# A change to a kernel

A Trainium2 kernel in Tile for eight cores. Each change is traced through the code before it is run; then its result is given, and at the end why.

## The inputs

From the reference program:

~~~python
D_MODEL = 1024
BATCH = 1
SEQ = 512
DEPTH = 1
N_META = 16
HGRN_DK = 128
HGRN_HEADS = D_MODEL // HGRN_DK
HGRN_DV = D_MODEL // HGRN_HEADS
HGRN_WIDTH = HGRN_HEADS * HGRN_DK
CHUNK = 64
POOL_WINDOWS = (2, 4, 8, 16)
POOL_GROUPS = len(POOL_WINDOWS)
POOL_GROUP_DIM = 128
POOL_WIDTH = POOL_GROUPS * POOL_GROUP_DIM
D_FF = -(-8 * D_MODEL // (3 * 256)) * 256
EPS = 1e-6
SPLIT_SIZES = (HGRN_WIDTH, HGRN_WIDTH, HGRN_HEADS * HGRN_DV, HGRN_HEADS * HGRN_DV,
               POOL_WIDTH, D_MODEL, D_MODEL)
SPLIT_POINTS = tuple(int(v) for v in np.cumsum(SPLIT_SIZES)[:-1])
IN_WIDTH = int(sum(SPLIT_SIZES))
kernel_name = "hgrn2_pool_gated_hybrid"
_drawn_inputs = setup_float32
def setup_float32(seed: int = 0) -> dict:
    key = jax.random.key(0)
    ks = jax.random.split(key, 17)
    f32 = jnp.float32
    def w(k, shape, fan_in):
        return jax.random.normal(k, shape, f32) * (fan_in ** -0.5)
    def gain(k, shape):
        return 1.0 + 0.02 * jax.random.normal(k, shape, f32)
    return {
        "x": jax.random.normal(ks[0], (BATCH, SEQ, D_MODEL), f32),
        "meta_tokens": jax.random.normal(ks[1], (N_META, D_MODEL), f32),
        "norm_mix_g": gain(ks[2], (DEPTH, D_MODEL)),
        "w_in": w(ks[3], (DEPTH, D_MODEL, IN_WIDTH), D_MODEL),
        "lb_raw": 0.5 * jax.random.normal(ks[4], (DEPTH + 1, HGRN_WIDTH), f32),
        "hgrn_norm_g": gain(ks[5], (DEPTH, HGRN_DV)),
        "pool_w": w(ks[6], (DEPTH, POOL_GROUPS, POOL_GROUP_DIM, POOL_GROUP_DIM), POOL_GROUP_DIM),
        "pool_scale": gain(ks[7], (DEPTH, POOL_WIDTH)),
        "w_branch_a": w(ks[8], (DEPTH, HGRN_HEADS * HGRN_DV, D_MODEL), HGRN_HEADS * HGRN_DV),
        "w_branch_b": w(ks[9], (DEPTH, POOL_WIDTH, D_MODEL), POOL_WIDTH),
        "w_out": w(ks[10], (DEPTH, D_MODEL, D_MODEL), D_MODEL),
        "norm_ffn_g": gain(ks[11], (DEPTH, D_MODEL)),
        "w_ffn_gate": w(ks[12], (DEPTH, D_MODEL, D_FF), D_MODEL),
        "w_ffn_up": w(ks[13], (DEPTH, D_MODEL, D_FF), D_MODEL),
        "w_ffn_down": w(ks[14], (DEPTH, D_FF, D_MODEL), D_FF),
        "norm_final_g": gain(ks[15], (D_MODEL,)),
    }
def setup_float32(seed=0):
    import zlib
    import numpy as np
    out = dict(_drawn_inputs(seed))
    spreads = {}
    factors = {'meta_tokens': 2.872,
     'norm_mix_g': 4.128,
     'lb_raw': 3.059,
     'hgrn_norm_g': 23.577,
     'pool_scale': 22.086,
     'norm_ffn_g': 15.952,
     'norm_final_g': 8.171}
    for name, (base, spread) in spreads.items():
        noise = np.random.default_rng([zlib.crc32(name.encode()), seed]).standard_normal(out[name].shape)
        drawn = base * np.exp(spread * noise) if base else spread * noise
        out[name] = __import__('jax').numpy.asarray(drawn.astype(out[name].dtype))
    for name, factor in factors.items():
        out[name] = (out[name] * factor).astype(out[name].dtype)
    return out
def setup_inputs():
    return {k: jnp.asarray(v).astype(jnp.bfloat16) for k, v in setup_float32(0).items()}
~~~

## The kernel

This version passes the check below.

~~~python
import contextlib
import numpy as np
import concourse.bass as bass
from concourse import mybir
ACT = mybir.ActivationFunctionType
ALU = mybir.AluOpType
BF = mybir.dt.bfloat16
F32 = mybir.dt.float32
U8 = mybir.dt.uint8
GROUPS = [list(range(8))]
EPS = 1e-6
WINDOWS = (2, 4, 8, 16)
LEVELS = (1, 2, 4, 8, 16)
OQ, OF, OI, OG, OP, OGA, OGB = 0, 1024, 2048, 3072, 4096, 4608, 5632
FF = 352
KT = (128, 128, 96)
SILU_SET, LN_SET = "silu_and_others", "natural_log_exp_and_others"
def input_shard_spec():
    ax = ("core_a", "core_b", "hbm")
    return {
        "x": (None, ax, None),
        "lb_raw": (None, ax),
        "w_ffn_gate": (None, None, ax),
        "w_ffn_up": (None, None, ax),
        "w_ffn_down": (None, ax, None),
    }
def _masks():
    s = np.arange(128) % 32
    cols = []
    t = np.arange(32)
    d = (s[:, None] == t[None, :]).astype(np.uint8)
    cols.append(d)
    for m in LEVELS:
        odd = np.array([x for x in range(32) if (x // m) % 2 == 1])
        v = ((s[:, None] // m) % 2 == 0) & ((s[:, None] // (2 * m)) == (odd[None, :] // (2 * m)))
        cols.append(v.astype(np.uint8))
    return np.concatenate(cols, axis=1)
def _bands():
    out = np.zeros((4, 128, 3, 128), np.float32)
    for g, w in enumerate(WINDOWS):
        for t in range(128):
            for j in range(w):
                if t >= j:
                    out[g, t - j, 0, t] += 1.0 / w
                else:
                    out[g, 128 + t - j, 1, t] += 1.0 / w
            out[g, t, 0, t] -= 1.0
        out[g, 0:16, 2] = out[g, 112:128, 1]
    return out.reshape(4, 128, 384)
def kernel(tc, ins, outs):
    nc = tc.nc
    import ml_dtypes
    bfn = ml_dtypes.bfloat16
    consts = {}
    consts["mask"] = nc.inline_tensor(_masks(), name="c_mask")
    consts["band"] = nc.inline_tensor(_bands().astype(bfn), name="c_band")
    r16 = np.arange(128) % 16
    r8 = np.arange(64) % 8
    consts["pair8"] = nc.inline_tensor(((r8[:, None] == r8[None, :]) / 1024.0).astype(np.float32), name="c_pair8")
    consts["pair"] = nc.inline_tensor(((r16[:, None] == r16[None, :]) / 1024.0).astype(np.float32), name="c_pair")
    with (
        tc.sbuf_pool(name="const", bufs=1) as cp,
        tc.sbuf_pool(name="w", bufs=1) as wp,
        tc.sbuf_pool(name="a", bufs=1) as ap,
        tc.psum_pool(name="ps", bufs=1) as pp,
    ):
        def sb(shape, dt, name, pool=ap, tag=None):
            return pool.tile(shape, dt, name=name, tag=tag or name)
        BUFS = {"A": 4, "B": 2, "L": 2}
        def bank(name, tag, dt=F32, cols=512):
            return pp.tile([128, cols], dt, name=name, tag=tag, bufs=BUFS[tag])
        nTh = [sb([128, 4, 576], BF, f"nT{h}") for h in range(2)]
        gr = [sb([128, 8, 64], BF, f"gr{u}") for u in range(2)]
        ybr = sb([128, 8, 64], BF, "ybr")
        yr = sb([128, 8, 64], BF, "yr")
        n2r = [sb([128, 8, 4, 64], BF, f"n2r{h}") for h in range(2)]
        rsr = sb([128, 8, 64], F32, "rsr")
        rr = [sb([128, 8, 128], BF, f"rr{i}") for i in range(3)] + [sb([128, 8, 64], BF, f"rr{i}") for i in (3, 4)]
        fr = [sb([128 if i < 3 else 64, 1024], BF, f"fr{i}") for i in range(5)]
        with contextlib.ExitStack() as stack:
            cc = stack.enter_context(tc.collective(
                replica_groups=GROUPS, sems=24,
                shared_outs=[t[:, :, 64:576] for t in nTh] + [ybr[:], yr[:], rsr[:]] + [t[:] for t in gr + n2r + rr + fr]))
            stack.enter_context(tc.manual_schedule(
                engines={mybir.EngineType.PE, mybir.EngineType.Activation, mybir.EngineType.SP, mybir.EngineType.Pool,
                         mybir.EngineType.DVE}))
            body(tc, ins, outs[0], consts, sb, bank, cp, wp, cc, nTh, gr, ybr, yr, n2r, rsr, rr, fr)
def body(tc, ins, out, consts, sb, bank, cp, wp, cc, nTh, gr, ybr, yr, n2r, rsr, rr, fr):
    nc = tc.nc
    w_in = ins["w_in"][0]
    sems = iter(cc.sems)
    def exchange(dst, src, recv, **kw):
        sem = next(sems)
        n = cc.remote_dma_broadcast_einops(dst, src, remote_sem=sem, **kw)
        cc.wait_inc(sem, n, acquire=[recv])
    xo = sb([64, 1024], BF, "xown")
    nc.sync.dma_start(out=xo[:], in_=ins["x"][0])
    pid = nc.sync.partition_id()
    wa = sb([128, 8, 1024], BF, "wa", wp)
    def load_wa(eng, k, n):
        eng.dma_start(out=wa[:, k:k + n], in_=ins["w_branch_a"][0][128 * k:128 * (k + n)].rearrange("(k p) c -> p k c", p=128))
    load_wa(nc.scalar, 0, 1)
    nc.scalar.preload_act_table_set(LN_SET)
    ident = sb([128, 128], BF, "ident", cp)
    nc.gpsimd.memset(ident[:], 0.0)
    nc.gpsimd.affine_select(out=ident[:], in_=ident[:], compare_op=ALU.not_equal, fill=1.0, base=0,
                            pattern=[[-1, 128]], channel_multiplier=1)
    gv = sb([8, 128], BF, "gv", cp)
    nc.scalar.dma_start(out=gv[:], in_=ins["norm_mix_g"][0].rearrange("(k p) -> k p", p=128))
    xf = sb([16, 1024], BF, "xfront", tag="u0")
    nc.gpsimd.dma_start(out=xf[:], in_=ins["meta_tokens"][:, :])
    lbr = sb([2, 128], BF, "lbr", cp)
    nc.gpsimd.dma_start(out=lbr[:], in_=ins["lb_raw"][:, :])
    pid_v = nc.vector.partition_id()
    def wsec(name, off, after=None):
        t = sb([128, 8, 128], BF, name, wp)
        if after is not None:
            nc.vector.tensor_copy(t[0:1, 0, 0:1], after)
        nc.sync.dma_start(
            out=t[:],
            in_=w_in[:, bass.ds(pid * 128 + off, 128)].rearrange("(k p) c -> p k c", p=128),
        )
        return t
    wf = wsec("wf", OF)
    wq = wsec("wq", OQ)
    eps = sb([128, 1], F32, "eps", cp)
    nc.vector.memset(eps[:], EPS)
    warm = sb([128, 512], BF, "warm")
    nc.vector.memset(warm[:], 0.0)
    warm_calls = []
    def keep_warm(n):
        warm_calls.append(n)
        ps_w = bank(f"ps_w{len(warm_calls)}", "L")
        for _ in range(n):
            nc.tensor.matmul(ps_w[:], lhsT=warm[:, 0:128], rhs=warm[:], start=True, stop=True)
    keep_warm(6)
    pid_t = nc.tensor.partition_id()
    ones_e = sb([128, 128], BF, "ones_e", cp)
    nc.gpsimd.memset(ones_e[:], 1.0 / 128)
    ones_d = sb([128, 128], BF, "ones_d", cp)
    nc.gpsimd.memset(ones_d[:], 1.0 / 1024)
    nc.gpsimd.memset(nTh[0][:, :, 32:48], 0.0)
    nc.gpsimd.memset(nTh[1][:, :, 32:48], 0.0)
    ss = sb([64, 4], F32, "ss")
    sqa = sb([64, 512], BF, "sqa")
    sqv = sb([64, 512], BF, "sqv")
    nc.scalar.activation(sqa[:], xo[:, 0:512], ACT.Square, scale=1.0 / 32, accum_out=ss[:, 0:1])
    nc.vector.scalar_tensor_tensor(out=sqv[:], in0=xo[:, 512:1024], scalar=1.0 / 1024, in1=xo[:, 512:1024],
                                   op0=ALU.mult, op1=ALU.mult, accum_out=ss[:, 1:2])
    nc.vector.tensor_tensor(out=ss[:, 2:3], in0=ss[:, 1:2], in1=eps[0:64, :], op=ALU.add)
    lgx = sb([64, 1], F32, "lgx")
    rsx = sb([64, 1], F32, "rsx")
    nc.scalar.activation(lgx[:], ss[:, 0:1], ACT.Ln, bias=ss[:, 2:3])
    nc.scalar.activation(rsx[:], lgx[:], ACT.Exp, scale=-0.5)
    nt = sb([64, 1024], BF, "nt", tag="u3")
    for h in range(2):
        nc.vector.tensor_scalar(nt[:, 512 * h:512 * h + 512], xo[:, 512 * h:512 * h + 512], rsx[:], None, op0=ALU.mult)
    ps_gv = bank("ps_gv", "B", BF, 1024)
    nc.tensor.transpose(ps_gv[:, 0:8], gv[:], ident[0:8, 0:8])
    g1f = sb([128, 8], F32, "g1f", cp)
    nc.vector.tensor_copy(g1f[:], ps_gv[:, 0:8])
    ns = sb([128, 2, 4, 64], BF, "ns")
    for h in range(2):
        ps_t = bank(f"ps_tx{h}", "A", BF, 1024)
        for k in range(4):
            c0 = 512 * h + 128 * k
            nc.tensor.transpose(ps_t[:, 64 * k:64 * k + 64], nt[:, c0:c0 + 128], ident[0:64, 0:64])
        for u in range(2):
            us = slice(2 * u, 2 * u + 2)
            nc.vector.tensor_tensor(
                out=ns[:, h, us], in0=ps_t[:, 128 * u:128 * u + 128].rearrange("p (k t) -> p k t", k=2),
                in1=g1f[:, 4 * h + 2 * u:4 * h + 2 * u + 2].unsqueeze(2).to_broadcast([128, 2, 64]), op=ALU.mult)
            exchange(nTh[h][:, us, 64:576].rearrange("d k (s t) -> d k s t", s=8), ns[:, h, us],
                     nTh[h][:, us, 64:576], repeat="R d k t -> S d k R t")
    wv = wsec("wv", OI, ns[0:1, 1, 3, 0:1])
    gw = sb([10, 128], BF, "gw", cp)
    nc.sync.dma_start(out=gw[0:8, :], in_=ins["norm_ffn_g"][0].rearrange("(k p) -> k p", p=128))
    nc.sync.dma_start(out=gw[8:9, :], in_=ins["pool_scale"][:, bass.ds((pid // 2) * 128, 128)])
    nc.sync.dma_start(out=gw[9:10, :], in_=ins["hgrn_norm_g"][:, :])
    mask = sb([128, 112], U8, "mask", cp)
    nc.sync.dma_start(out=mask[:], in_=consts["mask"][:, :])
    wog = wsec("wog", OG)
    wgt = sb([128, 8, 256], BF, "wgt", wp)
    nc.sync.dma_start(
        out=wgt[:], in_=w_in[:, bass.ds((pid % 2) * (OGB - OGA) + (pid // 2) * 256 + OGA, 256)].rearrange("(k p) c -> p k c", p=128))
    wpl = sb([128, 8, 128], BF, "wpl", wp)
    nc.sync.dma_start(out=wpl[:], in_=w_in[:, bass.ds((pid // 2) * 128 + OP, 128)].rearrange("(k p) c -> p k c", p=128))
    plw = sb([128, 128], BF, "plw", wp)
    nc.sync.dma_start(out=plw[:], in_=ins["pool_w"][0][bass.ds(pid // 2, 1)].rearrange("g c d -> c (g d)"))
    band = sb([128, 384], BF, "band", cp)
    nc.sync.dma_start(out=band[:], in_=consts["band"][bass.ds(pid // 2, 1)].rearrange("g s t -> s (g t)"))
    load_wa(nc.sync, 1, 3)
    load_wa(nc.sync, 4, 4)
    wb = sb([128, 4, 1024], BF, "wb", wp)
    def load_wb(h):
        nc.sync.dma_start(out=wb[:, 2 * h:2 * h + 2], in_=ins["w_branch_b"][0][256 * h:256 * h + 256].rearrange("(k p) c -> p k c", p=128))
    load_wb(0)
    load_wb(1)
    wo = sb([128, 8, 1024], BF, "wo", wp)
    def load_wo(i):
        k, n, c, w = (2 * i, 2, 0, 512) if i < 4 else (4 * (i % 2), 4, 256 * (i // 2), 256)
        nc.sync.dma_start(out=wo[:, k:k + n, c:c + w],
                          in_=ins["w_out"][0][128 * k:128 * (k + n), c:c + w].rearrange("(k p) c -> p k c", p=128))
    def gated_wo(i, by):
        k, c = (2 * i, 0) if i < 4 else (4 * (i % 2), 256 * (i // 2))
        nc.gpsimd.tensor_copy(wo[0:1, k, c:c + 1], by)
        load_wo(i)
    load_wo(0)
    load_wo(1)
    ssf = sb([16, 1], F32, "ssf")
    sqf = sb([16, 1024], BF, "sqf", tag="u1")
    nc.scalar.activation(sqf[:], xf[:], ACT.Square, scale=1.0 / 32, accum_out=ssf[:])
    lgf = sb([16, 1], F32, "lgf")
    rsf = sb([16, 1], F32, "rsf")
    nc.scalar.activation(lgf[:], ssf[:], ACT.Ln, bias=eps[0:16, :])
    nc.scalar.activation(rsf[:], lgf[:], ACT.Exp, scale=-0.5)
    nc.scalar.preload_act_table_set(SILU_SET)
    n_f = sb([16, 1024], BF, "nfront", tag="u2")
    nc.vector.tensor_scalar(n_f[:], xf[:], rsf[:], None, op0=ALU.mult)
    ps_x = bank("ps_x", "A", BF, 1024)
    for c in range(8):
        nc.tensor.transpose(ps_x[:, 64 * c:64 * c + 64], xo[:, 128 * c:128 * c + 128], ident[0:64, 0:64])
    xoT = sb([128, 512], BF, "xoT")
    nc.scalar.copy(xoT[:], ps_x[:, 0:512])
    def proj_steps(ps, w):
        def step(k):
            nc.tensor.matmul(ps[:], lhsT=w[:, k, :], rhs=nTh[k // 4][:, k % 4, 64:576], start=(k == 0), stop=(k == 7))
        return [lambda k=k: step(k) for k in range(8)]
    def run(steps):
        for s in steps:
            s()
    ps_f = bank("ps_f", "A")
    ps_q = bank("ps_q", "A")
    sf, sq = proj_steps(ps_f, wf), proj_steps(ps_q, wq)
    keep_warm(2)
    ps_lb = bank("ps_lb", "B", BF, 1024)
    nc.tensor.transpose(ps_lb[:, 0:2], lbr[:], ident[0:2, 0:2])
    lb2 = sb([128, 2], F32, "lb2")
    nc.vector.tensor_copy(lb2[:], ps_lb[:, 0:2])
    lbd = sb([128, 1], F32, "lbd")
    nc.vector.tensor_tensor(out=lbd[:], in0=lb2[:, 0:1], in1=lb2[:, 1:2], op=ALU.subtract)
    lbt = sb([128, 1], F32, "lbt")
    nc.scalar.activation(lbt[:], lbd[:], ACT.Tanh, scale=0.5)
    c1 = sb([128, 1], F32, "c1")
    nc1 = sb([128, 1], F32, "nc1")
    omc = sb([128, 1], F32, "omc")
    nc.vector.tensor_scalar(c1[:], lbt[:], -0.25, 0.25, op0=ALU.mult, op1=ALU.add)
    nc.vector.tensor_scalar(nc1[:], lbt[:], 0.25, -0.25, op0=ALU.mult, op1=ALU.add)
    nc.vector.tensor_scalar(omc[:], lbt[:], 0.25, 0.75, op0=ALU.mult, op1=ALU.add)
    run(sf[0:2] + sq[0:2] + sf[2:4] + sq[2:4] + sf[4:6])
    tpf = bank("tpf", "B", BF, 1024)
    for k in range(8):
        nc.tensor.transpose(tpf[:, 16 * k:16 * k + 16], n_f[:, 128 * k:128 * k + 128], ident[0:16, 0:16])
    for h in range(2):
        nc.vector.tensor_tensor(
            out=nTh[h][:, :, 48:64], in0=tpf[:, 64 * h:64 * h + 64].rearrange("p (k t) -> p k t", k=4),
            in1=g1f[:, 4 * h:4 * h + 4].unsqueeze(2).to_broadcast([128, 4, 16]), op=ALU.mult)
    run(sf[6:8])
    ps_ff = bank("ps_ff", "L")
    for k in range(8):
        nc.tensor.matmul(ps_ff[:, 0:32], lhsT=wf[:, k, :], rhs=nTh[k // 4][:, k % 4, 32:64], start=(k == 0), stop=(k == 7))
    tf = sb([128, 544], F32, "tf", tag="sg2")
    nc.scalar.activation(tf[:, 32:544], ps_f[:], ACT.Tanh, scale=0.5)
    nc.scalar.activation(tf[:, 0:32], ps_ff[:, 0:32], ACT.Tanh, scale=0.5)
    f = sb([128, 544], F32, "f")
    Kc = sb([128, 544], F32, "Kc")
    nc.vector.tensor_scalar(f[:], tf[:], c1[:], omc[:], op0=ALU.mult, op1=ALU.add)
    nc.vector.tensor_scalar(Kc[:], tf[:], nc1[:], c1[:], op0=ALU.mult, op1=ALU.add)
    kb = sb([128, 512], BF, "kb")
    nc.scalar.activation(kb[:], tf[:, 32:544], ACT.Identity, scale=nc1[:], bias=c1[:])
    run(sq[4:8])
    qb = sb([128, 512], BF, "qb")
    nc.scalar.activation(qb[:], ps_q[:], ACT.Silu)
    Qc = sb([128, 512], F32, "Qc")
    S32 = sb([128, 4, 32], BF, "S32")
    nc.gpsimd.memset(S32[:], 0.0)
    SD = sb([128, 4, 128], BF, "SD")
    nc.gpsimd.memset(SD[:], 0.0)
    SM = sb([128, 512], BF, "SM")
    nc.gpsimd.memset(SM[:], 0.0)
    vf = sb([128, 128], BF, "vfront")
    nc.gpsimd.memset(vf[:], 0.0)
    Ks = {m: sb([128, 512], BF, f"Ks{m}") for m in LEVELS if m > 1}
    for m in Ks:
        nc.gpsimd.memset(Ks[m][:], 0.0)
    E = {1: f[:, 0:544]}
    def next_products(m):
        n = 544 // (2 * m)
        t = sb([128, n], F32, f"E{2 * m}")
        v2 = E[m].rearrange("p (b two) -> p b two", two=2)
        nc.gpsimd.tensor_tensor(out=t[:].unsqueeze(2), in0=v2[:, :, 0:1], in1=v2[:, :, 1:2], op=ALU.mult)
        E[2 * m] = t[:]
    PQ = sb([128, 4, 16], F32, "PQ")
    PK = sb([128, 3, 16], F32, "PK")
    nc.gpsimd.memset(PQ[:, 0], 1.0)
    nc.gpsimd.memset(PK[:, 0], 1.0)
    eb = {}
    def block_products(l):
        if l == 0:
            eb[0] = E[32][:, 1:17]
        w = 1 << l
        nb = 16 // (2 * w)
        ev = eb[l].rearrange("p (b two) -> p b two", two=2)
        view = lambda t, a: t.rearrange("p (b two w) -> p b two w", two=2, w=w)[:, :, a, :]
        lo, hi = ev[:, :, 0:1].to_broadcast([128, nb, w]), ev[:, :, 1:2].to_broadcast([128, nb, w])
        if l < 3:
            eb[l + 1] = sb([128, nb], F32, f"E{64 << l}")[:]
            nc.gpsimd.tensor_tensor(out=eb[l + 1].unsqueeze(2), in0=ev[:, :, 0:1], in1=ev[:, :, 1:2], op=ALU.mult)
        if l == 0:
            nc.gpsimd.tensor_copy(view(PQ[:, 0], 1), lo)
            nc.gpsimd.tensor_copy(view(PK[:, 0], 0), hi)
        else:
            nc.gpsimd.tensor_copy(view(PQ[:, l], 0), view(PQ[:, l - 1], 0))
            nc.gpsimd.tensor_tensor(out=view(PQ[:, l], 1), in0=view(PQ[:, l - 1], 1), in1=lo, op=ALU.mult)
            if l < 3:
                nc.gpsimd.tensor_copy(view(PK[:, l], 1), view(PK[:, l - 1], 1))
                nc.gpsimd.tensor_tensor(out=view(PK[:, l], 0), in0=view(PK[:, l - 1], 0), in1=hi, op=ALU.mult)
    next_products(1)
    ps_v = bank("ps_v", "A")
    v = sb([128, 512], BF, "v")
    def v_step(i, k):
        nc.tensor.matmul(ps_v[:, 128 * i:128 * i + 128], lhsT=nTh[k // 4][:, k % 4, 64 + 128 * i:192 + 128 * i],
                         rhs=wv[:, k, :], start=(k == 0), stop=(k == 7))
    def v_steps(n):
        for a in range(4):
            v_step(n // 2, 4 * (n % 2) + a)
    def after_v():
        nc.scalar.copy(v[:], ps_v[:])
    def front_v():
        ps_vf = bank("ps_vf", "L")
        for k in range(8):
            nc.tensor.matmul(ps_vf[0:32, 0:128], lhsT=nTh[k // 4][:, k % 4, 32:64], rhs=wv[:, k, :], start=(k == 0), stop=(k == 7))
        return ps_vf
    def small_gains():
        ps_gw = bank("ps_gw", "B", BF, 1024)
        nc.tensor.transpose(ps_gw[:, 0:10], gw[:], ident[0:10, 0:10])
        pending.append(lambda: nc.scalar.copy(gwf[:], ps_gw[:, 0:10]))
    gwf = sb([128, 10], F32, "gwf", cp)
    g2f, plsf, hgf = gwf[:, 0:8], gwf[:, 8:9], gwf[:, 9:10]
    ps_og, ps_ga, ps_gb = (bank(n, "A") for n in ("ps_og", "ps_ga", "ps_gb"))
    def z_step(k):
        nc.tensor.matmul(ps_z[:, 0:272], lhsT=wpl[:, k, :], rhs=nTh[k // 4][:, k % 4, bass.ds((pid_t % 2) * 256 + 48, 272)],
                         start=(k == 0), stop=(k == 7))
    fill = ([lambda n=n: v_steps(n) for n in range(8)] + proj_steps(ps_og, wog))
    ga_steps, gb_steps = proj_steps(ps_ga, wgt[:, :, 0:128]), proj_steps(ps_gb, wgt[:, :, 128:256])
    fill += ga_steps[0:4]
    sog = sb([128, 512], F32, "sog")
    gs = [sb([128, 8, 64], BF, f"gs{u}") for u in range(2)]
    tg = [sb([128, 512], F32, f"tg{g}", tag=f"sg{g}") for g in range(2)]
    st8 = lambda t: t.rearrange("c (s t) -> c s t", s=8)
    def send_gate(u):
        exchange(gr[u][:], gs[u][:], gr[u][:], rearrange="R c S f -> S c R f")
    def gate_tanh(u):
        nc.scalar.activation(tg[u][:], (ps_ga, ps_gb)[u][:], ACT.Tanh, scale=0.5)
    def gate_end(u, eng):
        eng.tensor_scalar(gs[u][:], st8(tg[u][:]), 0.5, 0.5, op0=ALU.mult, op1=ALU.add)
        send_gate(u)
    after = {
        8: after_v,
        16: lambda: nc.scalar.activation(sog[:], ps_og[:], ACT.Silu),
    }
    done = [0]
    def filler(n):
        for _ in range(n):
            if done[0] < len(fill):
                fill[done[0]]()
                done[0] += 1
                if done[0] in after:
                    pending.append(after[done[0]])
    pending = []
    ready = []
    def flush(every=False):
        while ready:
            ready.pop(0)()
        ready.extend(pending)
        pending.clear()
        if every:
            while ready:
                ready.pop(0)()
                ready.extend(pending)
                pending.clear()
    def blocks32(ps, width, ks, qs):
        for i in range(4):
            for j in range(4):
                c0 = 128 * i + 32 * j
                nc.tensor.matmul(ps[32 * j:32 * j + 32, width * i:width * i + width], lhsT=ks[:, c0:c0 + 32],
                                 rhs=qs(i, j), start=True, stop=True)
    filler(4)
    ps_d = bank("ps_d", "L")
    blocks32(ps_d, 32, kb, lambda i, j: qb[:, 128 * i + 32 * j:128 * i + 32 * j + 32])
    late = [lambda: nc.vector.copy_predicated(S32[:], mask[:, 0:32].unsqueeze(1).to_broadcast([128, 4, 32]), ps_d[:, 0:128].rearrange("p (i t) -> p i t", i=4))]
    filler(4)
    for li, m in enumerate(LEVELS):
        nbk, nbq = 544 // (2 * m), 512 // (2 * m)
        ev = E[m].rearrange("p (b two) -> p b two", two=2)
        kv = Kc[:].rearrange("p (b two m) -> p b two m", two=2, m=m)
        qv = Qc[:].rearrange("p (b two m) -> p b two m", two=2, m=m)
        qs = sb([128, nbq, m], BF, f"Qs{m}")
        if m == 1:
            ks = kb
        else:
            ks = Ks[m]
            nc.gpsimd.tensor_copy(
                ks[:].rearrange("p (b two m) -> p b two m", two=2, m=m)[:, :, 0, :], kv[:, nbk - nbq:nbk, 0, :])
        for e in {1: (2,), 2: (4, 8), 4: (16,)}.get(m, ()):
            next_products(e)
        if m == 4:
            block_products(0)
        if m == 8:
            block_products(1)
        if m == 16:
            block_products(2)
            block_products(3)
        nc.vector.tensor_tensor(out=kv[:, :, 0, :], in0=kv[:, :, 0, :],
                                in1=ev[:, :, 1:2].to_broadcast([128, nbk, m]), op=ALU.mult)
        if m == 1:
            nc.vector.tensor_tensor(out=Qc[:], in0=qb[:], in1=f[:, 32:544], op=ALU.mult)
        nc.scalar.copy(qs[:], qv[:, :, 1, :])
        flush()
        nc.vector.tensor_tensor(out=qv[:, :, 1, :], in0=qv[:, :, 1, :],
                                in1=ev[:, nbk - nbq:nbk, 0:1].to_broadcast([128, nbq, m]), op=ALU.mult)
        late.pop()()
        ps_l = bank(f"ps_l{m}", "L")
        qf = qs[:].rearrange("p b m -> p (b m)")
        blocks32(ps_l, 16, ks, lambda i, j: qf[:, 16 * (4 * i + j):16 * (4 * i + j) + 16])
        so = S32[:].rearrange("p i (b two m) -> p i b two m", two=2, m=m)[:, :, :, 1, :]
        late.append(lambda so=so, li=li, m=m, ps_l=ps_l: nc.vector.copy_predicated(
            so, mask[:, 32 + 16 * li:48 + 16 * li].rearrange("p (b m) -> p b m", m=m).unsqueeze(1).to_broadcast([128, 4, 16 // m, m]),
            ps_l[:, 0:64].rearrange("p (i b m) -> p i b m", i=4, m=m)))
        filler(4)
        if m == 2:
            small_gains()
    KM = sb([128, 32], BF, "KM")
    nc.gpsimd.tensor_copy(KM[:], Kc[:, 0:32])
    ks32 = sb([128, 8, 32], BF, "ks32")
    qs32 = sb([128, 8, 32], BF, "qs32")
    half = lambda t, w, a: t.rearrange("p (b two w u) -> p b two w u", two=2, w=w, u=32)[:, :, a]
    nc.scalar.copy(qs32[:].unsqueeze(2), half(Qc[:], 1, 1))
    nc.gpsimd.tensor_copy(ks32[:].unsqueeze(2), half(Kc[:, 32:544], 1, 0))
    kx, qx = {}, {}
    def scaled(name, w, src, P, a, eng):
        l, nb = {2: 0, 4: 1, 8: 2}[w], 8 // w
        t = sb([128, 256], BF, f"{name}{w}")
        eng.tensor_tensor(
            out=t[:].rearrange("p (b w u) -> p b w u", w=w, u=32), in0=half(src, w, a),
            in1=P[:, l].rearrange("p (b two w) -> p b two w", two=2, w=w)[:, :, a].unsqueeze(3).to_broadcast([128, nb, w, 32]),
            op=ALU.mult)
        return t
    for w in (2, 4):
        qx[w] = scaled("qx", w, Qc[:], PQ, 1, nc.vector)
        kx[w] = scaled("kx", w, Kc[:, 32:544], PK, 0, nc.gpsimd)
    kx[8] = scaled("kx", 8, Kc[:, 32:544], PK, 0, nc.gpsimd)
    flush(True)
    run(ga_steps[4:6])
    ps_b = bank("ps_b", "B")
    pb = ps_b[:].rearrange("p (i t) -> p i t", i=4)
    for i in range(4):
        for h in range(2):
            nc.tensor.matmul(ps_b[64 * h:64 * h + 32, 128 * i + 64 * h + 32:128 * i + 64 * h + 64],
                             lhsT=ks32[:, 2 * i + h, :], rhs=qs32[:, 2 * i + h, :], start=True, stop=True)
    nc.scalar.copy(SD[0:32, :, 32:64], pb[0:32, :, 32:64])
    nc.scalar.copy(SD[64:96, :, 96:128], pb[64:96, :, 96:128])
    late.pop()()
    for j in range(4):
        if j % 2 == 0:
            nc.scalar.copy(SD[32 * j:32 * j + 32, :, 32 * j:32 * j + 32], S32[32 * j:32 * j + 32, :, :])
        else:
            nc.vector.tensor_copy(SD[32 * j:32 * j + 32, :, 32 * j:32 * j + 32], S32[32 * j:32 * j + 32, :, :])
    QM = sb([128, 512], BF, "QM")
    nc.vector.tensor_tensor(out=QM[:].rearrange("p (b u) -> p b u", u=32), in0=Qc[:].rearrange("p (b u) -> p b u", u=32),
                            in1=PQ[:, 3].unsqueeze(2).to_broadcast([128, 16, 32]), op=ALU.mult)
    qx[8] = scaled("qx", 8, Qc[:], PQ, 1, nc.vector)
    ps_vf = front_v()
    nc.scalar.copy(vf[0:32, :], ps_vf[0:32, 0:128])
    ps_c = bank("ps_c", "B")
    for i in range(4):
        nc.tensor.matmul(ps_c[0:64, 256 + 64 * i:320 + 64 * i], lhsT=kx[2][:, 64 * i:64 * i + 64],
                         rhs=qx[2][:, 64 * i:64 * i + 64], start=True, stop=True)
    for i in range(2):
        nc.tensor.matmul(ps_c[:, 128 * i:128 * i + 128], lhsT=kx[4][:, 128 * i:128 * i + 128],
                         rhs=qx[4][:, 128 * i:128 * i + 128], start=True, stop=True)
    nc.scalar.copy(SD[0:64, :, 64:128], ps_c[0:64, 256:512].rearrange("p (i t) -> p i t", i=4))
    S128 = sb([128, 2, 128], BF, "S128")
    nc.scalar.copy(S128[:].rearrange("p a b -> p (a b)"), ps_c[:, 0:256])
    run(ga_steps[6:8])
    ps_m = bank("ps_m", "L")
    nc.tensor.matmul(ps_m[0:32, :], lhsT=KM[:], rhs=QM[:], start=True, stop=True)
    nc.vector.tensor_copy(SM[0:32, 0:256], ps_m[0:32, 0:256])
    ps_e = bank("ps_e", "B")
    for i in range(2):
        nc.tensor.matmul(ps_e[:, 256 * i:256 * i + 256], lhsT=kx[8][:, 128 * i:128 * i + 128], rhs=qx[8][:], start=True, stop=True)
    S256 = sb([128, 2, 256], BF, "S256")
    nc.vector.tensor_copy(SM[0:32, 256:512], ps_m[0:32, 256:512])
    nc.scalar.copy(S256[:, 0], ps_e[:, 0:256])
    nc.scalar.copy(S256[:, 1], ps_e[:, 256:512])
    gate_tanh(0)
    gate_end(0, nc.gpsimd)
    nc.scalar.preload_act_table_set(LN_SET)
    zt = sb([128, 384], BF, "zt")
    ps_z = bank("ps_z", "B")
    for k in range(2):
        z_step(k)
    ps_o = [bank(f"ps_o{h}", "A") for h in range(2)]
    for h in range(2):
        for a in range(2):
            i = 2 * h + a
            o_i = ps_o[h][:, 128 * a:128 * a + 128]
            nc.tensor.matmul(o_i, lhsT=v[:, 128 * i:128 * i + 128], rhs=SD[:, i, :], start=True, stop=False)
            if a == 1:
                nc.tensor.matmul(o_i, lhsT=v[:, 128 * (i - 1):128 * i], rhs=S128[:, h, :], start=False, stop=False)
            nc.tensor.matmul(o_i, lhsT=vf[:], rhs=SM[:, 128 * i:128 * i + 128], start=False, stop=(h == 0))
            if h == 1:
                for s in range(2):
                    nc.tensor.matmul(o_i, lhsT=v[:, 128 * s:128 * s + 128], rhs=S256[:, s, 128 * a:128 * a + 128],
                                     start=False, stop=(s == 1))
    osb = sb([128, 512], F32, "osb")
    osq = sb([128, 512], BF, "osq")
    lgo = sb([128, 512], F32, "lgo")
    rso = sb([128, 512], BF, "rso")
    t1 = sb([128, 512], BF, "t1")
    ys = sb([128, 8, 64], BF, "ys")
    ysf = ys[:].rearrange("e s t -> e (s t)")
    ps_ms = [bank(f"ps_ms{h}", "L") for h in range(2)]
    hsl = [slice(0, 256), slice(256, 512)]
    for h in range(2):
        nc.vector.tensor_copy(osb[:, hsl[h]], ps_o[h][:, 0:256])
        nc.vector.tensor_tensor(out=osq[:, hsl[h]], in0=osb[:, hsl[h]], in1=osb[:, hsl[h]], op=ALU.mult)
        for k in range(max(2, 4 * h), 4 * h + 4):
            z_step(k)
        nc.tensor.matmul(ps_ms[h][:, 0:256], lhsT=ones_e[:], rhs=osq[:, hsl[h]], start=True, stop=True)
    for h in range(2):
        nc.scalar.activation(lgo[:, hsl[h]], ps_ms[h][:, 0:256], ACT.Ln, bias=eps[:])
        nc.vector.scalar_tensor_tensor(out=t1[:, hsl[h]], in0=osb[:, hsl[h]], scalar=hgf, in1=sog[:, hsl[h]], op0=ALU.mult, op1=ALU.mult)
    zc = sb([128, 272], BF, "zc")
    nc.vector.tensor_copy(zc[:], ps_z[:, 0:272])
    for h in range(2):
        nc.scalar.activation(rso[:, hsl[h]], lgo[:, hsl[h]], ACT.Exp, scale=-0.5)
        nc.vector.tensor_tensor(out=ysf[:, hsl[h]], in0=t1[:, hsl[h]], in1=rso[:, hsl[h]], op=ALU.mult)
    ps_zt = bank("ps_zt", "B", BF, 1024)
    run(gb_steps[0:4])
    for b, (c0, n) in enumerate(((16, 128), (144, 128), (0, 16))):
        nc.tensor.transpose(ps_zt[0:n, 128 * b:128 * b + 128], zc[:, c0:c0 + n], ident[:])
    nc.vector.tensor_copy(zt[:, 0:256], ps_zt[:, 0:256])
    nc.vector.tensor_copy(zt[0:16, 256:384], ps_zt[0:16, 256:384])
    gated_wo(2, rso[0:1, 0:1])
    load_wo(3)
    load_wo(4)
    exchange(yr[:], ys[:], yr[:], rearrange="R e S t -> S e R t")
    run(gb_steps[4:6])
    ps_p = bank("ps_p", "B")
    for b in range(2):
        p_b = ps_p[:, 128 * b:128 * b + 128]
        nc.tensor.matmul(p_b, lhsT=zt[:, 128 * b:128 * b + 128], rhs=band[:, 0:128], start=True, stop=False)
        if b == 0:
            nc.tensor.matmul(p_b, lhsT=zt[0:16, 256:384], rhs=band[0:16, 256:384], start=False, stop=True)
        else:
            nc.tensor.matmul(p_b, lhsT=zt[:, 0:128], rhs=band[:, 128:256], start=False, stop=True)
    run(gb_steps[6:8])
    nc.scalar.preload_act_table_set(SILU_SET)
    pl = sb([128, 256], BF, "pl")
    nc.vector.tensor_copy(pl[:], ps_p[:, 0:256])
    ps_y = [bank(f"ps_y{h}", "B") for h in range(2)]
    for h in range(2):
        nc.tensor.matmul(ps_y[h][:, 0:256], lhsT=plw[:], rhs=pl[:], start=True, stop=True)
    gate_tanh(1)
    ybs = sb([128, 8, 64], BF, "ybs")
    yv = [ybs[:, 4 * h:4 * h + 4].rearrange("d s t -> d (s t)") for h in range(2)]
    nc.vector.tensor_scalar(yv[0], ps_y[0][:, 0:256], plsf, None, op0=ALU.mult)
    nc.scalar.mul(yv[1], ps_y[1][:, 0:256], plsf)
    exchange(ybr[:], ybs[:], ybr[:], rearrange="R d S t -> S d R t")
    nc.scalar.preload_act_table_set(LN_SET)
    gated_wo(5, ybs[0:1, 0, 0:1])
    load_wo(6)
    load_wo(7)
    gate_end(1, nc.vector)
    yb = sb([128, 4, 64], BF, "yb")
    wg = sb([128, 8, FF], BF, "wg", wp)
    wu = sb([128, 8, FF], BF, "wu", wp)
    def load_gu(u, n2q=None):
        if n2q is not None:
            nc.gpsimd.tensor_copy(wg[0:1, 2 * u, 0:1], n2q)
        for t, n in ((wg, "w_ffn_gate"), (wu, "w_ffn_up")):
            nc.sync.dma_start(out=t[:, 2 * u:2 * u + 2], in_=ins[n][0][256 * u:256 * u + 256].rearrange("(k p) c -> p k c", p=128))
    load_gu(0)
    mg = sb([128, 8, 64], BF, "mg")
    mA = sb([128, 8, 64], BF, "mA")
    hT = sb([128, 8, 64], F32, "hT")
    hsq = sb([128, 8, 64], BF, "hsq")
    n2 = sb([128, 8, 64], BF, "n2")
    tB = sb([128, 8, 64], BF, "tB")
    pick = lambda t, u: t[:].rearrange("p (c u) t -> p c u t", u=2)[:, :, u]
    gate = lambda u, ab: gr[u][:].rearrange("p (c ab) t -> p c ab t", ab=2)[:, :, ab]
    psv = lambda t: t[:, 0:256].rearrange("p (c t) -> p c t", c=4)
    ps_As = []
    def gated_A(u):
        nc.vector.tensor_tensor(out=pick(mA, u), in0=psv(ps_As[u]), in1=gate(u, 0), op=ALU.mult)
    for u in range(2):
        ps_A = bank(f"ps_A{u}", "A")
        for c in range(4):
            c0 = 256 * c + 128 * u
            for k in range(8):
                nc.tensor.matmul(ps_A[:, 64 * c:64 * c + 64], lhsT=wa[:, k, c0:c0 + 128], rhs=yr[:, k, :],
                                 start=(k == 0), stop=(k == 7))
        if u == 1:
            nc.vector.tensor_copy(yb[:].unsqueeze(2), ybr[:].rearrange("d (g h) t -> d g h t", h=2)[:, :, bass.ds(pid_v // 4, 1)])
        ps_As.append(ps_A)
        gated_A(u)
    TOK = (16, 16, 16, 8, 8)
    START = (0, 16, 32, 48, 56)
    hhi = [sb([128, 8 * n], BF, f"hhi{i}") for i, n in enumerate(TOK)]
    hlo = [sb([128, 8 * n], BF, f"hlo{i}") for i, n in enumerate(TOK)]
    ps_h0 = [bank(f"ps_h0{c}", "BBLL"[c]) for c in range(4)]
    ps_h1 = [None, None]
    def wo_mm(ps, c, k, stop):
        nc.tensor.matmul(ps, lhsT=wo[:, k, 128 * c:128 * c + 128], rhs=mg[:, k, :], start=False, stop=stop)
    def x_mm(ps, c):
        nc.tensor.matmul(ps, lhsT=ident[:], rhs=xoT[:, 64 * c:64 * c + 64], start=True, stop=False)
    def merge_add(u, cut):
        nc.vector.tensor_tensor(out=pick(mg, u)[:, cut], in0=pick(mA, u)[:, cut], in1=pick(tB, u)[:, cut], op=ALU.add)
    for n, (u, cs) in enumerate(((0, (0, 1)), (0, (2, 3)), (1, (0, 1)), (1, (2, 3)))):
        ps_B = bank(f"ps_B{n}", "A")
        for i, c in enumerate(cs):
            c0 = 256 * c + 128 * u
            for g in range(4):
                nc.tensor.matmul(ps_B[:, 64 * i:64 * i + 64], lhsT=wb[:, g, c0:c0 + 128], rhs=yb[:, g, :],
                                 start=(g == 0), stop=(g == 3))
        cut = slice(cs[0], cs[-1] + 1)
        nc.vector.tensor_tensor(out=pick(tB, u)[:, cut], in0=ps_B[:, 0:64 * len(cs)].rearrange("p (c t) -> p c t", t=64),
                                in1=gate(u, 1)[:, cut], op=ALU.mult)
        if n == 1:
            merge_add(0, slice(0, 4))
    for c in range(4):
        x_mm(ps_h0[c][:, 0:64], c)
    merge_add(1, slice(0, 2))
    merge_add(1, slice(2, 4))
    gt = sb([1, 8], BF, "gt")
    nc.scalar.copy(gt[:], mg[0:1, 7, 0:8])
    nc.scalar.copy(wg[0:1, 2, 0:1], gt[0:1, 0:1])
    def hq(c, n=2):
        part = n2r[c // 4][:, :, c % 4:c % 4 + n]
        exchange(part.rearrange("d s c t -> d s (c t)"), n2[:, c:c + n].rearrange("d c t -> d (c t)"), part, repeat="R d f -> S d R f")
    for c in range(4):
        for k in (0, 2, 4, 6):
            wo_mm(ps_h0[c][:, 0:64], c, k, False)
    for c in range(4):
        for k in (1, 3, 5, 7):
            wo_mm(ps_h0[c][:, 0:64], c, k, k == 7)
        if c % 2 == 0:
            nc.vector.tensor_scalar(n2[:, c], ps_h0[c][:, 0:64], g2f[:, c:c + 1], None, op0=ALU.mult)
            if c == 0:
                load_gu(1)
        else:
            nc.scalar.mul(n2[:, c], ps_h0[c][:, 0:64], g2f[:, c:c + 1])
    hq(0, 1)
    hq(1, 1)
    for c in range(4):
        nc.vector.tensor_copy(hT[:, c], ps_h0[c][:, 0:64])
    load_gu(2, hT[0:1, 1, 0:1])
    hq(2)
    for q in (2, 3):
        ps_h = bank(f"ps_h{q}", "A")
        for i in range(2):
            c = 2 * q + i
            x_mm(ps_h[:, 64 * i:64 * i + 64], c)
            for k in range(8):
                wo_mm(ps_h[:, 64 * i:64 * i + 64], c, k, k == 7)
        hv = ps_h[:, 0:128].rearrange("p (c t) -> p c t", c=2)
        nc.vector.tensor_tensor(out=n2[:, 2 * q:2 * q + 2], in0=hv, in1=g2f[:, 2 * q:2 * q + 2].unsqueeze(2).to_broadcast([128, 2, 64]), op=ALU.mult)
        if q == 2:
            for _ in range(2):
                nc.gpsimd.tensor_copy(gt[:], hT[0:1, 3, 0:8])
            hq(4)
            nc.scalar.activation(hsq[:, 0:4], hT[:, 0:4], ACT.Square)
        nc.scalar.copy(hT[:, 2 * q:2 * q + 2], hv)
    nc.scalar.activation(hsq[:, 4:8], hT[:, 4:8], ACT.Square)
    load_gu(3, hsq[0:1, 7, 0:1])
    for _ in range(2):
        nc.gpsimd.tensor_copy(gt[:], hsq[0:1, 7, 0:8])
    hq(6)
    ps_hs = bank("ps_hs", "A")
    def hs_steps(h):
        for c in range(4 * h, 4 * h + 4):
            nc.tensor.matmul(ps_hs[:, 0:64], lhsT=ones_d[:], rhs=hsq[:, c, :], start=(c == 0), stop=(c == 7))
    hs_steps(0)
    hid = [sb([128, 512], BF, f"hid{j}") for j in range(3)]
    def ffn_mm(ps, w, j, q, ks):
        M = KT[j]
        for k in ks:
            nc.tensor.matmul(ps[0:M, 0:256], lhsT=w[:, k, 128 * j:128 * j + M], rhs=n2r[k // 4][:, :, k % 4, 32 * q:32 * q + 32],
                             start=(k == 0), stop=(k == 7))
    pgu = [(bank(f"pg{j}0", t), bank(f"pu{j}0", t)) for j, t in enumerate("BLA")]
    def quarter(ks):
        for j in range(3):
            ffn_mm(pgu[j][0], wg, j, 0, ks)
            ffn_mm(pgu[j][1], wu, j, 0, ks)
    quarter((0,))
    quarter((1,))
    hs_steps(1)
    lgh = sb([128, 64], F32, "lgh")
    nc.scalar.activation(lgh[:], ps_hs[:, 0:64], ACT.Ln, bias=eps[:])
    rsh = sb([128, 64], F32, "rsh")
    nc.scalar.activation(rsh[:], lgh[:], ACT.Exp, scale=-0.5)
    nc.scalar.preload_act_table_set(SILU_SET)
    exchange(rsr[:], rsh[:], rsr[:], repeat="R d t -> S d R t")
    wd = sb([128, 3, 1024], BF, "wd", wp)
    nc.gpsimd.tensor_copy(wd[0:1, 0, 0:1], n2[0:1, 7, 63:64])
    nc.sync.dma_start(out=wd[:, 0:2, :], in_=ins["w_ffn_down"][0][0:256, :].rearrange("(k p) c -> p k c", p=128))
    nc.sync.dma_start(out=wd[0:96, 2, :], in_=ins["w_ffn_down"][0][256:352, :])
    pair = sb([128, 128], F32, "pair", cp)
    nc.sync.dma_start(out=pair[:], in_=consts["pair"][:, :])
    g3 = sb([128, 128], BF, "g3", cp)
    nc.sync.dma_start(
        out=g3[:], in_=ins["norm_final_g"].rearrange("(c n) -> c n", c=8).unsqueeze(1).to_broadcast([8, 16, 128]))
    pair8 = sb([64, 64], F32, "pair8", cp)
    nc.sync.dma_start(out=pair8[:], in_=consts["pair8"][:, :])
    g38 = sb([64, 128], BF, "g38", cp)
    nc.sync.dma_start(
        out=g38[:], in_=ins["norm_final_g"].rearrange("(c n) -> c n", c=8).unsqueeze(1).to_broadcast([8, 8, 128]))
    for i, n in enumerate(TOK):
        hsrc = hT[:, :, START[i]:START[i] + n]
        hv, lv = (t[i][:].rearrange("d (c p) -> d c p", c=8) for t in (hhi, hlo))
        nc.gpsimd.tensor_copy(hv, hsrc)
        nc.gpsimd.tensor_tensor(out=lv, in0=hsrc, in1=hv, op=ALU.subtract)
    gsu = {}
    def ffn_v(j, t):
        return t[0:KT[j], 0:256].rearrange("f (s t) -> f s t", s=8)
    def ffn_g(pg, j, q):
        M = KT[j]
        gn = sb([128, 256], BF, f"gn{j}{q}", tag=f"gn{j}")
        nc.vector.tensor_tensor(out=ffn_v(j, gn), in0=ffn_v(j, pg), in1=rsr[0:M, :, 32 * q:32 * q + 32], op=ALU.mult)
        sg = sb([128, 256], BF, f"sg{j}{q}", tag=f"sgb{j}")
        nc.scalar.activation(sg[0:M, :], gn[0:M, :], ACT.Silu)
        gsu[j, q] = sg
    def ffn_u(pu, j, q):
        un = sb([128, 256], BF, f"un{j}{q}", tag=f"un{j}")
        nc.vector.tensor_tensor(out=ffn_v(j, un), in0=ffn_v(j, pu), in1=rsr[0:KT[j], :, 32 * q:32 * q + 32], op=ALU.mult)
        gsu[j, q] = gsu[j, q], un
    def ffn_h(j, q):
        M = KT[j]
        v4 = lambda t: t[0:M, :].rearrange("f (s i p) -> f s i p", i=2, s=8)
        sg, un = gsu[j, q]
        nc.vector.tensor_tensor(
            out=hid[j][0:M, 256 * q:256 * q + 256].rearrange("f (i s p) -> f s i p", i=2, s=8),
            in0=v4(sg), in1=v4(un), op=ALU.mult)
    def ffn_out(pg, pu, j, q):
        ffn_g(pg, j, q)
        ffn_u(pu, j, q)
        ffn_h(j, q)
    dn = [sb([128, 1024], BF, f"dn{i}", tag=f"u{i}") for i in range(3)]
    def down(ps, i, hf, js):
        for j in js:
            M = KT[j]
            nc.tensor.matmul(ps[:], lhsT=hid[j][0:M, 128 * i:128 * i + 128], rhs=wd[0:M, j, 512 * hf:512 * hf + 512],
                             start=(j == 0), stop=(j == 2))
    def down_out(ps, i, hf):
        if hf == 0 or i == 1:
            nc.scalar.copy(dn[i][:, 512 * hf:512 * hf + 512], ps[:])
        else:
            nc.vector.tensor_copy(dn[i][:, 512 * hf:512 * hf + 512], ps[:])
    def scatter(i):
        exchange(rr[i][:], dn[i][:], rr[i][:], rearrange="R (S p) (c n) -> S (c p) R n", sizes={"p": 16, "c": 8, "n": 128})
    def down_chunk(i, between=None):
        for hf in range(2):
            ps = bank(f"ps_dn{i}{hf}", "A")
            down(ps, i, hf, (0, 1, 2))
            if hf == 0 and between is not None:
                between()
            down_out(ps, i, hf)
        scatter(i)
    def down_small(a):
        ds = sb([128, 8, 64], BF, f"ds{a}")
        for g, copy in enumerate((nc.scalar.copy, nc.vector.tensor_copy)):
            ps = bank(f"ps_ds{a}{g}", "A")
            for c in range(4 * g, 4 * g + 4):
                for j in range(3):
                    M = KT[j]
                    nc.tensor.matmul(ps[:, 64 * (c % 4):64 * (c % 4) + 64], lhsT=wd[0:M, j, 128 * c:128 * c + 128],
                                     rhs=hid[j][0:M, 384:512].rearrange("f (s p) -> f s p", p=16)[:, :, 8 * a:8 * a + 8],
                                     start=(j == 0), stop=(j == 2))
            copy(ds[:, :, 32 * g:32 * g + 32].rearrange("n s (c p) -> n c s p", p=8),
                 ps[:, 0:256].rearrange("n (c s p) -> n c s p", c=4, p=8))
        exchange(rr[3 + a][:], ds[:], rr[3 + a][:], rearrange="R n S f -> S n R f")
    zt = {}
    ps_res = {}
    def residual(i, tag):
        M = 8 * TOK[i]
        ps_s = ps_res[i] = bank(f"ps_s{i}", tag)
        nc.tensor.matmul(ps_s[0:M, 0:128], lhsT=hhi[i][:], rhs=ident[:], start=True, stop=False)
        nc.tensor.matmul(ps_s[0:M, 0:128], lhsT=hlo[i][:], rhs=ident[:], start=False, stop=False)
    def sums(i, rs=range(8)):
        M = 8 * TOK[i]
        ps_s = ps_res[i]
        for r in rs:
            if i < 3:
                nc.tensor.matmul(ps_s[:, 0:128], lhsT=ident[:], rhs=rr[i][:, r, :], start=False, stop=(r == 7))
            else:
                nc.tensor.matmul(ps_s[0:M, 0:128], lhsT=rr[i][:, r, :], rhs=ident[:], start=False, stop=(r == 7))
        if rs[-1] < 7:
            return
        zsq = sb([128, 128], F32, f"zsq{i}")
        zss = sb([128, 1], F32, f"zss{i}")
        nc.scalar.activation(zsq[0:M, :], ps_s[0:M, 0:128], ACT.Square, accum_out=zss[0:M, :])
        zt[i] = (ps_s, zss, ps_s)
    def side_sums(i):
        t4 = sb([128, 4, 128], F32, f"sum{i}", tag="lgo")
        add = nc.vector.tensor_tensor
        return t4, (lambda: add(out=t4[:], in0=rr[i][:, 0:4, :], in1=rr[i][:, 4:8, :], op=ALU.add),
                    lambda: add(out=t4[:, 0:2, :], in0=t4[:, 0:2, :], in1=t4[:, 2:4, :], op=ALU.add),
                    lambda: add(out=t4[:, 0:1, :], in0=t4[:, 0:1, :], in1=t4[:, 1:2, :], op=ALU.add))
    def side_z(i, t):
        ps_s = bank(f"ps_s{i}", "B")
        nc.tensor.matmul(ps_s[:, 0:128], lhsT=hhi[i][:], rhs=ident[:], start=True, stop=False)
        nc.tensor.matmul(ps_s[:, 0:128], lhsT=hlo[i][:], rhs=ident[:], start=False, stop=True)
        z = sb([128, 128], F32, f"z{i}")
        nc.vector.tensor_tensor(out=z[:], in0=ps_s[:, 0:128], in1=t[:, 0], op=ALU.add)
        return z, ps_s
    def side_sq(i, z, ps_z):
        zsq = sb([128, 128], F32, f"zsq{i}")
        zss = sb([128, 1], F32, f"zss{i}")
        nc.scalar.activation(zsq[:], z[:], ACT.Square, accum_out=zss[:])
        zt[i] = (z, zss, ps_z)
    nrm = {}
    def finish_rz(i):
        M = 8 * TOK[i]
        ps_s, zss, ps_z = zt[i]
        nc.tensor.matmul(ps_z[0:M, 256:257], lhsT=(pair if i < 3 else pair8)[:], rhs=zss[0:M, :], start=True, stop=True)
        lz = sb([128, 1], F32, f"lz{i}")
        rz = sb([128, 1], F32, f"rz{i}")
        nc.scalar.activation(lz[0:M, :], ps_z[0:M, 256:257], ACT.Ln, bias=eps[0:M, :])
        nc.scalar.activation(rz[0:M, :], lz[0:M, :], ACT.Exp, scale=-0.5)
        nrm[i] = rz
    def finish_out(i):
        M = 8 * TOK[i]
        fo = sb([M, 128], BF, f"fo{i}")
        nc.vector.scalar_tensor_tensor(out=fo[:], in0=zt[i][0][0:M, 0:128], scalar=nrm[i][0:M, :], in1=(g3 if i < 3 else g38)[:],
                                       op0=ALU.mult, op1=ALU.mult)
        nrm[i] = fo
    def store(i):
        nc.sync.dma_start(out=out[0].rearrange("(s t) d -> s t d", s=8)[:, START[i]:START[i] + TOK[i], :], in_=fr[i][:])
    def hold(i):
        nc.gpsimd.tensor_copy(fr[i][0:1, 0:1], fr[i][0:1, 0:1])
    def finish_send(i, then=store):
        exchange(fr[i][:], nrm[i][:], fr[i][:], repeat="R (c p) n -> S (R p) (c n)", sizes={"p": TOK[i], "c": 8, "n": 128})
        if then is not None:
            then(i)
    def finish(i):
        finish_rz(i)
        finish_out(i)
        finish_send(i)
    def gate_up(q, j, tag):
        pg, pu = bank(f"pg{j}{q}", tag), bank(f"pu{j}{q}", tag)
        ffn_mm(pg, wg, j, q, range(8))
        ffn_mm(pu, wu, j, q, range(8))
        ffn_out(pg, pu, j, q)
    pgu1 = [bank(f"p{n}01", "A") for n in "gu"]
    for ks in ((2, 3), (4, 5)):
        for gu, w in enumerate((wg, wu)):
            for j in range(3):
                ffn_mm(pgu[j][gu], w, j, 0, ks)
            ffn_mm(pgu1[gu], w, 0, 1, range(0, 4) if ks[0] == 2 else ks)
    for j in range(3):
        ffn_mm(pgu[j][0], wg, j, 0, (6, 7))
        ffn_mm(pgu[j][1], wu, j, 0, (6, 7))
        ffn_g(pgu[j][0], j, 0)
        if j > 0:
            ffn_h(j - 1, 0)
        ffn_u(pgu[j][1], j, 0)
    for ps, w in zip(pgu1, (wg, wu)):
        ffn_mm(ps, w, 0, 1, (6, 7))
    ffn_g(pgu1[0], 0, 1)
    ffn_h(2, 0)
    ffn_u(pgu1[1], 0, 1)
    ffn_h(0, 1)
    pg11, pu11 = bank("pg11", "B"), bank("pu11", "B")
    ffn_mm(pg11, wg, 1, 1, range(8))
    down_chunk(0)
    ffn_mm(pu11, wu, 1, 1, range(8))
    ffn_out(pg11, pu11, 1, 1)
    down_chunk(1)
    t0, adds = side_sums(0)
    for add in adds:
        add()
    z0 = side_z(0, t0)
    side_sq(0, *z0)
    gate_up(1, 2, "L")
    nc.scalar.preload_act_table_set(LN_SET)
    residual(1, "B")
    sums(1)
    finish_rz(0)
    finish_out(0)
    finish_send(0, None)
    def between():
        finish_rz(1)
        finish_out(1)
        finish_send(1, None)
    down_chunk(2, between)
    down_small(0)
    hold(0)
    store(0)
    store(1)
    down_small(1)
    for i in (2, 3, 4):
        residual(i, "LLB"[i - 2])
    sums(2)
    sums(3, range(0, 7))
    finish_rz(2)
    finish_out(2)
    sums(3, (7,))
    finish_send(2)
    sums(4)
    finish(3)
    finish(4)
~~~

## The check

Each version is built for the chip and then run in the instruction-level simulator with its race detector on. The run must end, and the outputs must be finite and agree with the reference within bounds. A version can fail by a data race, a semaphore race, a deadlock, NaN or inf, wrong values, a read of memory that it has not written, or a refusal by the build. The simulator fills memory that was never written with NaN and refuses most reads of bytes that still belong to an earlier tile. Tile gives a tile its slot at its first write; tiles of one tag take their slots in the order in which the code first writes them, while other ready work may be reordered; a deadlock over slots is found when the kernel is built.

## Change 1, to the kernel above

~~~diff
--- before.py
+++ after.py
@@ -525,8 +525,10 @@
     for h in range(2):
         nc.vector.tensor_copy(osb[:, hsl[h]], ps_o[h][:, 0:256])
         nc.vector.tensor_tensor(out=osq[:, hsl[h]], in0=osb[:, hsl[h]], in1=osb[:, hsl[h]], op=ALU.mult)
-        for k in range(max(2, 4 * h), 4 * h + 4):
+        for k in ((2, 3, 4), (5, 6, 7))[h]:
             z_step(k)
+        if h == 1:
+            run(gb_steps[0:1])
         nc.tensor.matmul(ps_ms[h][:, 0:256], lhsT=ones_e[:], rhs=osq[:, hsl[h]], start=True, stop=True)
     for h in range(2):
         nc.scalar.activation(lgo[:, hsl[h]], ps_ms[h][:, 0:256], ACT.Ln, bias=eps[:])
@@ -537,7 +539,7 @@
         nc.scalar.activation(rso[:, hsl[h]], lgo[:, hsl[h]], ACT.Exp, scale=-0.5)
         nc.vector.tensor_tensor(out=ysf[:, hsl[h]], in0=t1[:, hsl[h]], in1=rso[:, hsl[h]], op=ALU.mult)
     ps_zt = bank("ps_zt", "B", BF, 1024)
-    run(gb_steps[0:4])
+    run(gb_steps[1:4])
     for b, (c0, n) in enumerate(((16, 128), (144, 128), (0, 16))):
         nc.tensor.transpose(ps_zt[0:n, 128 * b:128 * b + 128], zc[:, c0:c0 + n], ident[:])
     nc.vector.tensor_copy(zt[:, 0:256], ps_zt[:, 0:256])
@@ -826,6 +828,11 @@
         nc.tensor.matmul(ps_z[0:M, 256:257], lhsT=(pair if i < 3 else pair8)[:], rhs=zss[0:M, :], start=True, stop=True)
         lz = sb([128, 1], F32, f"lz{i}")
         rz = sb([128, 1], F32, f"rz{i}")
+        nrm[i] = rz
+        if i < 2:
+            nc.vector.tensor_scalar(lz[:], ps_z[:, 256:257], EPS, None, op0=ALU.add)
+            nc.gpsimd.tensor_scalar(rz[:], lz[:], -0.5, None, op0=ALU.pow)
+            return
         nc.scalar.activation(lz[0:M, :], ps_z[0:M, 256:257], ACT.Ln, bias=eps[0:M, :])
         nc.scalar.activation(rz[0:M, :], lz[0:M, :], ACT.Exp, scale=-0.5)
         nrm[i] = rz
@@ -883,9 +890,9 @@
     z0 = side_z(0, t0)
     side_sq(0, *z0)
     gate_up(1, 2, "L")
-    nc.scalar.preload_act_table_set(LN_SET)
     residual(1, "B")
     sums(1)
+    nc.scalar.preload_act_table_set(LN_SET)
     finish_rz(0)
     finish_out(0)
     finish_send(0, None)
~~~

### Trace

1. Hunk by hunk.
   - Hunk 1: the z steps are split (2,3,4)/(5,6,7), and `run(gb_steps[0:1])` moves ahead of the second `ps_ms` matmul. It touches `ps_z` (tag B), `ps_gb` (tag A, 4 slots) and `ps_ms1` (tag L).
   - Hunk 2: `run(gb_steps[0:4])` becomes `[1:4]`.
   - Hunk 3: in `finish_rz`, `nrm[i] = rz` comes early. For i = 0, 1, `lz` comes from a VectorE add and `rz` from a GpSimd pow, followed by `return`.
   - Hunk 4: `preload_act_table_set(LN_SET)` moves from before `residual(1, "B")` to after `sums(1)`.

2. Does every z step run exactly once and in order? Steps 0 and 1 run before `ps_o`. The old split gave `range(max(2, 0), 4)` = 2,3 and then 4..7; the new one gives 2,3,4 and then 5,6,7. `start=(k == 0)` and `stop=(k == 7)` still fall on the first and last step of `ps_z`. `zc` copies `ps_z` after both trips, so it sees all eight.

3. Does the gate accumulation stay whole? `gb_steps` runs 0, then 1..3, then `[4:6]` and `[6:8]`: eight steps, each once. Step 0 carries `start=True`, which clears bits in `ps_gb`'s own bank only. The `ps_ms[1]` matmul between steps 0 and 1 writes an L bank, a different one, so the group is undisturbed. `gate_tanh(1)` still follows step 7.

4. Does the earlier first write of `ps_gb` alter the slots of tag A? First writes run: tx0, tx1, x, f; then q, v, og, ga in those four slots; then o0 (after q) and o1 (after v). `ps_gb` was next before and is next now, since both `ps_o` tiles are written above the loop. It takes the slot of `ps_og`, whose reader is the `sog` Silu queued by `after[16]` and emitted at the latest by `flush(True)`. That ACT work needs nothing from the later PE matmuls. `ps_A0` still comes after `ps_gb`. No cycle arises on PE.

5. Are the new `finish_rz` operands legal? `nc.vector.tensor_scalar(lz[:], ps_z[:, 256:257], EPS, ...)` has one PSUM input, an fp32 immediate and an SBUF output; the PSUM page allows VectorE such a read. `EPS` is the module constant 1e-6. For i = 0, 1, `TOK` is 16, so M = 128: the matmul with `pair` fills all 128 rows of column 256, and `[:]` reads no unwritten row. The pow reads `lz` and writes `rz`, both SBUF, so the rule that GpSimd cannot touch PSUM is kept. Whether GpSimd takes `ALU.pow` is something the Trainium skill does not say; `gate_end(0, nc.gpsimd)` shows only that the same instruction form is built with mult and add. This stays as residual build risk.

6. Are the values the same? Old: exp(-0.5·ln(ms + eps)). New: (ms + eps)^-0.5, with ms + eps positive because zss sums squares. It is equal mathematically, and in fp32 up to rounding and the error of ScalarE's `Ln` and `Exp` tables.

7. Are the readers ordered? `finish_out` takes `nrm[i][0:M, :]` as a pointer scalar on VectorE, produced by GpSimd; its read of `rz` is an ordinary tile access, for which Tile adds the waits, as for `lz` across VectorE and GpSimd. The first assignment `nrm[i] = rz` precedes the return, so the name exists. For i = 1, `finish_out` also reads `ps_s` columns 0:128; the pair matmul's `start=True` clears bits, not data, and the sums stopped at r = 7.

8. Could the pow block the Pool queue? Its neighbours are the earlier hhi/hlo copies and the later `hold(0)`. pow(0) needs `lz`, the pair matmul and zss(0); pow(1) needs zss(1), which needs `rr[1]`. Every core issues `scatter(1)` before either pow in code order, so no core withholds data while waiting. `hold(0)` waits for `fr[0]` and comes after `between()` has issued pow(1). If exchanges are issued from Pool, which the printed lines do not show, pow(0) merely precedes its own send. No cycle.

9. What of the PSUM slots in tag B? `ps_s4` reuses a slot of B. The last readers of `ps_s0` are now VectorE's add and of `ps_s1` `finish_out(1)`, both before `residual(4)` in code.

10. Does the moved table load leave an activation without its table? The Square in `sums(1)` now runs under the SiLU set. `side_sq(0)` already ran Square between SILU_SET and LN_SET, and the ScalarE page says a load is placed before each activation needing one. The next Ln and Exp are in `finish_rz(2)`, after the preload.

11. No fault was found. The riskiest new access is the pow on GpSimd: its data are closed by the VectorE write of `lz[:]` just above, but its acceptance is closed by no printed line. The forecast is a pass, with a build refusal as the leading alternative.

Verdict before the run: it passes the check (chance of passing: 87 in 100).

### Result

The version was refused by the build.

~~~text
AssertionError: tensor_scalar on nc.gpsimd: op0=pow and op1=bypass must each be one of bypass, add, subtract, mult, max, min, is_equal, is_gt, is_ge, is_le, is_lt, the Pool engine's TENSOR_SCALAR op set (neuron-cc: NCC_IXCG966 "Instruction engine check failed (Pool)"; a bit-vector op pair is a Vector-engine-only form there, NCC_IBIR766). not_equal and the bit-vector ops run on nc.vector.tensor_scalar; divide, pow, mod and abs_max on neither engine's tensor_scalar
~~~

## Trying a fix

Step 5 left the acceptance of pow as a build risk, and the message settles it. The refused call is `nc.gpsimd.tensor_scalar(rz[:], lz[:], -0.5, None, op0=ALU.pow)`, new in `finish_rz`; op1=bypass comes from the missing second op and is allowed. The code first reaches the call in `finish_rz(0)`. Moving it to VectorE would not help, as the message bars pow from both engines' `tensor_scalar`. No other printed line uses pow, and the `add` and `mult` of the other calls are in the listed set. A repair has to supply (ms + eps)^-0.5 from `lz`. `Ln` followed by `Exp` with scale -0.5 does so on ScalarE, as for the later chunks. The VectorE add, the early return and the moved table load are not the fault and stay.

~~~diff
--- before.py
+++ after.py
@@ -832,5 +832,6 @@
         if i < 2:
             nc.vector.tensor_scalar(lz[:], ps_z[:, 256:257], EPS, None, op0=ALU.add)
-            nc.gpsimd.tensor_scalar(rz[:], lz[:], -0.5, None, op0=ALU.pow)
+            nc.scalar.activation(lz[:], lz[:], ACT.Ln)
+            nc.scalar.activation(rz[:], lz[:], ACT.Exp, scale=-0.5)
             return
         nc.scalar.activation(lz[0:M, :], ps_z[0:M, 256:257], ACT.Ln, bias=eps[0:M, :])
~~~

No pow is left, and `lz` already holds ms + eps, so `Ln` needs no bias. M is 128 for i = 0 and 1, so every row is written. `LN_SET` is loaded after `sums(1)` and before `finish_rz(0)`. The in-place `Ln` keeps one input and output range, and no tile is added. The remaining risk is a second fault hidden by the refusal, in the earlier `ps_gb` write or the moved load; both orders look free of cycles. Chance of passing: 93 in 100.

The patched version passed the check.

The pass confirms that the build accepts the version once pow is gone, with the early `ps_gb` step and the moved table load kept, though neither was tested alone; the patched version was not run on a chip. The patch cures the refusal. It gives up the inverse root off ScalarE: `Ln` and `Exp` for i = 0 and 1 are back there, and only the addition of eps stays on VectorE.

## Why change 1 failed

An instruction form on an engine takes only its own set of operators, and that pow exists as an `ALU` name does not widen the set. The rule and the set come from the build's message, so it is decided while the program is built, whatever the order, the operands or the data.

Before the change these lines were safe because `finish_rz` raised nothing to a power: it formed the inverse root on ScalarE from a logarithm and an exponential. `gate_end(0, nc.gpsimd)` kept to mult and add.

On a chip. The build refuses this version, so no program exists and nothing reaches a chip.

The trace in hindsight. The false conclusion is in step 11. Step 5 asked the right question, whether GpSimd takes `ALU.pow`, and left it open as "residual build risk". Step 11 repeated that the line's "acceptance is closed by no printed line", yet it said that no fault was found and forecast a pass at 87.

The code offered a warning. The other GpSimd `tensor_scalar`, in `gate_end(0, nc.gpsimd)`, uses mult and add, and the GpSimd `tensor_tensor` calls use mult and subtract. The kernel before the change has pow nowhere. The change therefore brought in an operator new to the whole program, in one added line. That shows novelty, not illegality, but it called for a lower forecast.

The pow that parts of steps 6 to 8 treat as an instruction that runs was refused in the first version and is absent from the patched version. The patched version's pass agrees with steps 2 to 4, and with what step 10 says of the Square, on the hunks that it keeps, and no second fault showed.

To carry over. When a change puts an ALU operator into an instruction form on an engine where the kernel has not yet used it, check that operator against the op set of that instruction form on that engine. Where nothing at hand answers, lower the forecast: a form seen with mult and add is no evidence for pow.
